# A change to a kernel

A Trainium2 kernel in raw Bass for eight cores. Each change is traced through the code before it is run; then its result is given, and at the end why.

## The inputs

From the reference program:

~~~python
D_MODEL = 1024
BATCH = 1
SEQ = 2048
DEPTH = 1
CHUNK = 64
HEAD_DIM = 64
N_HEADS_A = 8
KV_A = 2
GROUP_A = N_HEADS_A // KV_A
WINDOW = 128
WINDOW_CHUNKS = WINDOW // CHUNK
N_HEADS_B = 8
Q_BLOCK = 128
WIDTH_A = N_HEADS_A * HEAD_DIM
WIDTH_B = N_HEADS_B * HEAD_DIM
MIX_WIDTH = WIDTH_A + WIDTH_B
D_FF = ((8 * D_MODEL + 3 * 256 - 1) // (3 * 256)) * 256
SPLITS = (WIDTH_A, KV_A * HEAD_DIM, KV_A * HEAD_DIM, WIDTH_B, WIDTH_B, WIDTH_B, N_HEADS_B)
IN_COLS = sum(SPLITS)
EPS = 1e-6
ATTN_SCALE = HEAD_DIM ** -0.5
NEG_INF = -1e30
kernel_name = 'hybrid_swa_sink_fox_adaln_block'
_drawn_inputs = setup_inputs
def setup_inputs(seed: int = 0) -> dict:
    key = jax.random.key(seed)
    ks = jax.random.split(key, 16)
    nrm = jax.random.normal
    D = D_MODEL
    return {
        'x': nrm(ks[0], (BATCH, SEQ, D), jnp.float32),
        'c': nrm(ks[1], (BATCH, D), jnp.float32),
        'w_ada': nrm(ks[2], (DEPTH, D, 6 * D), jnp.float32) * D ** -0.5,
        'b_ada': 0.02 * nrm(ks[3], (DEPTH, 6 * D), jnp.float32),
        'g_norm_mix': 1.0 + 0.02 * nrm(ks[4], (DEPTH, D), jnp.float32),
        'w_in': nrm(ks[5], (DEPTH, D, IN_COLS), jnp.float32) * D ** -0.5,
        'b_forget': jax.random.uniform(ks[6], (DEPTH, N_HEADS_B), jnp.float32, 1.0, 4.0),
        'sinks': 0.5 * nrm(ks[7], (DEPTH, N_HEADS_A), jnp.float32),
        'g_grp_a': 1.0 + 0.02 * nrm(ks[8], (DEPTH, WIDTH_A), jnp.float32),
        'g_grp_b': 1.0 + 0.02 * nrm(ks[9], (DEPTH, WIDTH_B), jnp.float32),
        'w_out': nrm(ks[10], (DEPTH, MIX_WIDTH, D), jnp.float32) * MIX_WIDTH ** -0.5,
        'g_norm_ffn': 1.0 + 0.02 * nrm(ks[11], (DEPTH, D), jnp.float32),
        'w_gate_up': nrm(ks[12], (DEPTH, D, 2 * D_FF), jnp.float32) * D ** -0.5,
        'w_down': nrm(ks[13], (DEPTH, D_FF, D), jnp.float32) * D_FF ** -0.5,
        'g_final': 1.0 + 0.02 * nrm(ks[14], (D,), jnp.float32),
    }
def setup_inputs(seed=0):
    import zlib
    import numpy as np
    out = dict(_drawn_inputs(seed))
    spreads = {}
    factors = {'g_norm_mix': 4.794,
     'sinks': 8.0,
     'g_grp_a': 7.115,
     'g_grp_b': 7.728,
     'g_norm_ffn': 4.846,
     'g_final': 2.917}
    for name, (base, spread) in spreads.items():
        noise = np.random.default_rng([zlib.crc32(name.encode()), seed]).standard_normal(out[name].shape)
        drawn = base * np.exp(spread * noise) if base else spread * noise
        out[name] = __import__('jax').numpy.asarray(drawn.astype(out[name].dtype))
    for name, factor in factors.items():
        out[name] = (out[name] * factor).astype(out[name].dtype)
    return out
~~~

## The kernel

This version passes the check below. Parts that the changes do not touch are left out, as marked.

~~~python
from contextlib import ExitStack
import concourse.bass as bass
from concourse import mybir
from concourse.alu_op_type import AluOpType as ALU
F32 = mybir.dt.float32
F32R = mybir.dt.float32r
ACT = mybir.ActivationFunctionType
AXX = mybir.AxisListType.X
CORES = 8
P = 128
D = 1024
S = 2048
HD = 64
HA, KVA, HB = 8, 2, 8
GA = HA // KVA
WA, WB = HA * HD, HB * HD
DFF = 2816
EPS = 1e-6
SCALE = HD ** -0.5
INV_SCALE = 8.0
NEG = -1e30
DT = D // P
# ... lines 23 to 29 left out
OWN = 2 * P
GROUP = 4 * P
HALF = 2 * P
NG = S // GROUP
NPAIR = HB // 2
# ... lines 35 to 37 left out
V_BADA, V_GMIX, V_GFFN, V_GGRP = 0, 16, 24, 32
V_ROWS = 40
RAW, MISC = 3, 3
# ... lines 41 to 48 left out
        self.ones = self.sbuf("ones", [P, P])
        self.eps = self.sbuf("eps", [P, 1])
        self.cols = self.sbuf("cols", [P, V_ROWS])
        self.mod = self.sbuf("mod", [P, 48])
        self.c_act = self.sbuf("c_act", [P, DT])
        self.a_mix = self.sbuf("a_mix", [P, DT])
# ... lines 55 to 71 left out
class Plan:
    TILES_V = 6
    def __init__(self):
# ... lines 75 to 81 left out
        tick = {job: n for n, job in enumerate(self.dense)}
        base = [tick["v", g, 0, 0] for g in range(NG)]
        self.base = base
        self.units = [("a", 0, j, s) for j in range(4) for s in range(2)]
        at = [tick["va", 1] + u for u in range(8)]
# ... lines 87 to 133 left out
        NT = max(max(c_at), len(self.dense) - 1) + 2
        extra = {n: [] for n in range(NT)}
        loads = {n: [] for n in range(NT)}
        place = 0
        for n in range(3, len(U)):
            place = max(place, self.w_free[n] + 1)
            extra[place].append(("w", n))
            if n + RAW < len(U):
                loads[place + 1].append(("raw", n + RAW))
# ... lines 143 to 157 stand in the diff
            for i in range(2):
                extra[hl + i].append(("hl", n, i))
            if n + 2 < self.NH:
                loads[hl + 3].append(("x", n + 2))
        self.slot_free = {3: tick["va", 2], 4: tick["q", 7]}
# ... lines 163 to 170 stand in the diff
                if b + MISC < self.stats[-1][0] + 4:
# ... lines 172 to 179 stand in the diff
        self.gates_at = {base[g] + 6: g for g in range(NG)}
        for g in range(NG):
            extra[base[g] + 4].append(("fd", g))
# ... lines 183 to 190 left out
        for v, first in enumerate((base[0] + 9, base[1] + 4, base[2] + 8, base[3] + 3)):
            for i in range(DT):
                n = v * DT + i
                extra[first + i].append(("lp", n))
                if n + MISC < NLATE:
                    loads[first + i + 1].append(("late_in", n + MISC))
            self.late_sum_at[first + DT + 1] = v
# ... lines 198 to 204 stand in the diff
        out = []
        for k in range(NT):
            if 0 < k <= len(self.dense):
# ... lines 208 to 219 left out
            out += [("fa", g) for g in range(NG) if base[g] + 4 == k]
            out += [("logits", u) for u in range(self.NU) if at[u] == k]
# ... lines 222 to 228 stand in the diff
            elif item[0] == "C":
                self.acc.append(("c", item[1]))
# ... lines 231 to 240 left out
        self.A = {job: n for n, job in enumerate(self.acc)}
def stage_mix(k, d, y, gate_row, ahead, base):
    nc = k.nc
    plan = Plan()
    A, NU, units, dense = plan.A, plan.NU, plan.units, plan.dense
    NACC = 3
    NSLOT = 3
    N_ADA, ADA_RING = 2 * DT, 10
    top = [base]
    def at(name, shape, dt=F32, offset=None):
        size = 4
        for n in shape[1:]:
            size *= n
        if offset is None:
            offset = top[0]
            top[0] = -(-(offset + size) // 32) * 32
        return nc.alloc_sbuf_tensor_at(name, shape, dt, offset=offset)
    xs = [at(f"x_half{s}", [P, DT, HALF]) for s in range(2)]
# ... lines 259 to 264 stand in the diff
        h_lo.append(at(f"h_lo{s}", [P, DT, HALF], F32R))
    halo_hi = at("halo_hi", [P, DT, P], F32R, offset=h_at + 2 * DT * HALF * 4)
    halo_lo = at("halo_lo", [P, DT, P], F32R, offset=h_at + 2 * DT * HALF * 4 + DT * P * 4)
    q_b = at("q_b", [P, NPAIR, 2, OWN], F32R)
    acc0 = at("ada_sum", [P, 2 * D], offset=top[0])
    bias = [at(f"bias{s}", [P, 2, GROUP]) for s in range(3)]
# ... lines 271 to 275 left out
    ada = [at(f"ada{s}", [P, D], offset=v_at + s * D * 4) for s in range(ADA_RING)]
# ... lines 277 to 285 left out
    late = at("late_sum", [P, D], offset=a_at)
# ... lines 287 to 293 left out
    lsoft = at("forget_soft", [P, 4, HB])
    step = at("forget_step", [P, NG, HB])
# ... lines 296 to 302 stand in the diff
    with ExitStack() as st:
        acc = k.banks("p_acc", NACC, st)
        sc = k.banks("p_sc", 2, st)
# ... lines 306 to 312 stand in the diff
    ada_in, raw_in, x_in, st_in = k.sems("ada_in", ADA_RING), k.sems("raw_in", RAW), k.sems("x_in", 2), k.sems("st_in", MISC)
    bias_in, rr_in, late_in = k.sems("bias_in", 3), k.sems("rr_in", 2), k.sems("late_in", MISC)
    LAST_ST = plan.stats[-1][0] + 4
    a_view = d["w_ada"].rearrange("o (p t) n -> p (o t) n", t=DT)
    hi_jobs = [n for n, job in enumerate(plan.acc) if job[0] in ("q", "ka", "va", "v", "k")]
# ... lines 318 to 323 stand in the diff
            return halo_hi, halo_lo, w
        return h_hi[slot], h_lo[slot], w
# ... lines 326 to 366 left out
        cols = slice(x * HALF, (x + 1) * HALF)
        return bank[:, 0:HALF], k_b[p % 2][:, 0, cols], k_b[p % 2][:, 1, cols]
    M_AT, count = [], 0
# ... lines 370 to 372 left out
    D_AT, count = [], 0
# ... lines 374 to 389 left out
    with nc.Block() as block:
        @block.sync
        def _(sp):
            def load_x(n):
                kind, g, w, _ = plan.halves[n]
                src = d["x_halo"] if kind == "halo" else d["x_half"][0 if kind == "own" else n - 1]
                if n >= 2:
                    if n - 2 < plan.FAST:
                        sp.wait_ge(E["lo_f"], (n - 1) * DT)
                    else:
                        sp.wait_ge(E["h_lo_slow"], 2 * slow_index(n - 2) + 2)
                sp.dma_start(xs[n % 2][:, :, 0:w], src.rearrange("p (t n) -> p t n", t=DT)).then_inc(x_in[n % 2], 16)
# ... lines 402 to 408 stand in the diff
                sp.dma_start(raw[n % RAW][:, 0:DT * unit_width(n)], raw_src(n)).then_inc(raw_in[n % RAW], 16)
            def load_ada(s):
                if s >= ADA_RING:
                    sp.wait_ge(E["ada_acc"], s - ADA_RING + 1)
# ... lines 413 to 427 stand in the diff
                    sp.wait_ge(E["scaled"], 4 * DT)
                elif g == 4:
                    sp.wait_ge(E["t1"], 2)
                src = d["rs_rows"][g, 0:n, :].rearrange("n p -> (n p)").partition_broadcast(P)
                sp.dma_start(rr[g % 2][:, 0:n * P], src).then_inc(rr_in[g % 2], 16)
            def load_late(n):
                v, t = divmod(n, DT)
                if n >= MISC:
                    sp.wait_ge(E["late_acc"], n - MISC + 1)
                col = plan.LATE[v] * D
                sp.dma_start(misc[n % MISC][:, :], a_view[:, t, col:col + D]).then_inc(late_in[n % MISC], 16)
            def load_bias(u):
# ... lines 440 to 442 left out
                if kind == "a":
                    src, dst = d["band"][s, j], bias[u % 3][:, :, 0:2 * P]
                else:
                    src, dst = d["nf_rows"][g, 2 * j:2 * j + 2, :].partition_broadcast(P), bias[u % 3][:, :, :]
# ... lines 447 to 494 stand in the diff
                elif item[0] == "rsave":
                    save_rstd(item[1])
# ... lines 497 to 512 left out
                elif item[0] == "late0" or item[0] == "late1" and item[1] < 3:
# ... lines 514 to 516 left out
                    sp.dma_start(late[0:1, :], d["b_ada"][:, col:col + D]).then_inc(E["late_in_row"], 16)
                    if v == 0:
                        sp.wait_ge(E["sq_done"], LAST_ST)
                        for n in range(MISC):
                            load_late(n)
            sp.wait_ge(E["h_lo_slow"], 2 * (plan.NH - plan.FAST))
            sp.dma_start(ahead.raw0[:, 0:KG * D].rearrange("p (t c) -> p t c", c=D),
# ... lines 524 to 530 stand in the diff
                nc.gpsimd.tensor_tensor(w_lo[:, slot, :, 0:w], raw_part(n), f32(w_hi[:, slot, :, 0:w]), ALU.subtract)\
                  .then_inc(E["w_lo"], 1)
            smalls = [0]
            def small(instr):
                smalls[0] += 1
                instr.then_inc(E["pool_small"], 1)
            def after_small():
                pool.wait_ge(E["pool_small"], smalls[0])
            def variance(g):
                c0, n = plan.stats[g]
                pool.wait_ge(E["sq_done"], c0 + n)
                nc.gpsimd.tensor_scalar(var[:, c0:c0 + n], ss[:, c0:c0 + n], 1.0 / D, EPS, ALU.mult, ALU.add).then_inc(E["v_set"], 1)
# ... lines 543 to 550 stand in the diff
                after_small()
                small(nc.gpsimd.tensor_scalar(rt[:, c], rt[:, c], -0.5, 1.5, ALU.mult, ALU.add))
                after_small()
                nc.gpsimd.tensor_tensor(rstd[:, c], rstd[:, c], rt[:, c], ALU.mult).then_inc(E["rs_done"], 1)
            for n in range(3):
                low_w(n)
            for item in plan.items:
# ... lines 558 to 561 left out
                elif item[0] == "nw":
                    newton(item[1])
                elif item[0] == "t1":
# ... lines 565 to 571 stand in the diff
                    _, n, i = item
                    hh, hl, w = h_parts(n)
                    rows = slice(i * DT // 2, (i + 1) * DT // 2)
# ... lines 575 to 583 left out
                elif item[0] == "late0" or item[0] == "late1" and item[1] < 3:
# ... lines 585 to 587 left out
                    else:
                        last = ("l", v - 1, 0 if plan.LATE[v - 1] in (3, 4) else 1)
                        pool.wait_ge(E["job_free"], A[last] + 1)
                    nc.gpsimd.memset(late[:, :], 0.0).then_inc(E["late_cleared"], 1)
        @block.tensor
        def _(pe):
            def bank_of(n):
# ... lines 595 to 624 stand in the diff
                else:
                    pe.wait_ge(E["h_lo_slow"], 2 * slow_index(n) + 2)
# ... lines 627 to 735 left out
            def gates(g):
# ... lines 737 to 742 left out
                for b in range(4):
                    last = nc.tensor.matmul(bank[:, P:P + HB], k.ones[:, :], lg[:, 3 + b, :], start=b == 0, stop=b == 3)
                last.then_inc(E["job_done"], 1)
# ... lines 746 to 752 stand in the diff
                        nc.tensor.matmul(bank[:, :], k.ones[:, :], late[:, half * 512:(half + 1) * 512], start=True, stop=True)\
                          .then_inc(E["job_done"], 1)
            for item in plan.items:
                if item[0] == "job":
                    job(item[1])
                elif item[0] == "rt":
                    rows_of_rstd(item[1], bank_of(A["rt", item[1]])).then_inc(E["job_done"], 1)
# ... lines 760 to 772 left out
        def _(act):
            def square(b):
                act.wait_ge(st_in[b % MISC], load_count(b, MISC))
                nc.scalar.activation(misc[b % MISC][:, :], misc[b % MISC][:, :], ACT.Square, accum_out=ss[:, b:b + 1])\
# ... lines 777 to 785 stand in the diff
                act.wait_ge(raw_in[n % RAW], load_count(n, RAW))
                if plan.w_free[n] is not None:
                    act.wait_ge(E["job_done"], A[dense[plan.w_free[n]]] + 1)
                nc.scalar.activation(w_hi[:, slot, :, 0:w], raw_part(n), ACT.Copy).then_inc(E["w_hi"], 1)
            def high_fast(n, rows=range(DT)):
                hh, _, w = h_parts(n)
                if n in plan.slot_free:
                    act.wait_ge(E["job_done"], A[dense[plan.slot_free[n]]] + 1)
# ... lines 794 to 818 stand in the diff
                elif item[0] == "rs":
                    root(item[1])
# ... lines 821 to 827 stand in the diff
                    for t in range(2 * i, 2 * i + 2):
                        last = nc.scalar.activation(xs[n % 2][:, t, :], xs[n % 2][:, t, :], ACT.Identity, bias=k.mod[:, t:t + 1],
                                                    scale=k.a_mix[:, t:t + 1])
                    last.then_inc(E["h32"], 1)
                elif item[0] == "hl":
                    _, n, i = item
                    rows = slice(i * DT // 2, (i + 1) * DT // 2)
                    act.wait_ge(E["h32"], 4 * (slow_index(n) + 1))
                    act.wait_ge(E["job_done"], A[dense[plan.slot_free[n]]] + 1)
                    nc.scalar.activation(h_parts(n)[0][:, rows, :], xs[n % 2][:, rows, :], ACT.Copy).then_inc(E["h_hi_slow"], 1)
                elif item[0] == "ev":
                    n = A[dense[item[1]]]
                    src, hi, _ = job_out(dense[item[1]], acc[n % NACC])
                    readers_done(act, dense[item[1]])
                    act.wait_ge(E["job_done"], n + 1)
                    scale = -SCALE if dense[item[1]][0] == "q" else 1.0
# ... lines 844 to 851 left out
                elif item[0] == "exp":
# ... lines 853 to 859 left out
                    for hd in range(2):
                        nc.scalar.activation(prob[u % 2][:, hd, 0:w], prob[u % 2][:, hd, 0:w], ACT.Exp, bias=m_neg[:, u, hd:hd + 1],
                                             scale=-1.0, accum_out=dn[:, u, hd:hd + 1]).then_inc(E["e_done"], 1)
# ... lines 863 to 870 left out
                elif item[0] == "fa":
# ... lines 872 to 876 left out
                    nc.scalar.activation(lsoft[:, :, :], lsoft[:, :, :], ACT.Exp, scale=-1.0).then_inc(E["f_act"], 1)
                    act.wait_ge(E["f_act"], 3 * g + 2)
                    nc.scalar.activation(lsoft[:, :, :], lsoft[:, :, :], ACT.Ln, bias=1.0).then_inc(E["f_act"], 1)
        @block.vector
        def _(dve):
            smalls = [0]
            def small(instr):
                smalls[0] += 1
# ... lines 885 to 911 stand in the diff
            def low(n, t):
                hh, hl, w = h_parts(n)
                dve.wait_ge(E["hi_f"], n * DT + t + 1)
                nc.vector.scalar_tensor_tensor(hl[:, t, 0:w], xs[n % 2][:, t, 0:w], k.mod[:, t:t + 1], f32(hh[:, t, 0:w]),
                                               ALU.add, ALU.subtract).then_inc(E["lo_f"], 1)
            def h_fast(n, ts=range(DT)):
                for t in ts:
                    scale_rows(n, range(t, t + 1))
                    if t >= ts.start + 2:
                        low(n, t - 2)
                low(n, ts.stop - 2)
                low(n, ts.stop - 1)
            nc.vector.memset(k.ones[:, :], 1.0).then_inc(E["ones_set"], 1)
# ... lines 925 to 935 stand in the diff
                    nc.vector.tensor_scalar(acc0[:, cols], ada[s % ADA_RING][:, :], k.c_act[:, 0:1], None, ALU.mult)\
                      .then_inc(E["ada_acc"], 1)
                else:
                    dve.wait_ge(E["ada_acc"], s)
                    nc.vector.scalar_tensor_tensor(acc0[:, cols], ada[s % ADA_RING][:, :], k.c_act[:, s % DT:s % DT + 1], acc0[:, cols],
                                                   ALU.mult, ALU.add).then_inc(E["ada_acc"], 1)
                if s == 1:
# ... lines 943 to 977 stand in the diff
            def logits(u):
                kind, g, j, s = units[u]
# ... lines 980 to 986 left out
                else:
                    dve.wait_ge(bias_in[u % 3], load_count(u, 3))
                dve.wait_ge(E["s_done"], u + 1)
                lowest = m_neg if kind == "b" and g == 0 else least
                for hd in range(2):
                    last = nc.vector.tensor_tensor_reduce(out=prob[u % 2][:, hd, 0:w], in0=sc[hd][:, 0:w], in1=bias[u % 3][:, hd, 0:w],
# ... lines 993 to 998 stand in the diff
                    for hd in range(2):
                        last = nc.vector.tensor_scalar(m_neg[:, u, hd:hd + 1], least[:, u, hd:hd + 1], nsink[:, j, hd:hd + 1], None, ALU.min)
                    last.then_inc(E["m_ready"], 1)
                elif g:
                    v = plan.former[u]
                    dve.wait_ge(E["job_free"], A["g", g - 1] + 1)
# ... lines 1005 to 1022 left out
            def output(u):
# ... lines 1024 to 1047 left out
                    nc.vector.tensor_copy(both, bank[:, 0:2 * HD]).then_inc(E["job_free"], 1)
# ... lines 1049 to 1071 left out
                if last_group:
                    dve.wait_ge(E["job_free"], n + 1)
                    for hd in range(2):
                        part = y[:, s, col[hd]:col[hd] + HD]
# ... lines 1076 to 1083 left out
            def forget_bias(g):
                n = A["g", g]
                bank = acc[n % NACC]
                dve.wait_ge(E["job_done"], n + 1)
                if g:
                    dve.wait_ge(E["nf_saved"], 64 * g)
                nc.vector.tensor_copy(nf_sb[:, :], bank[0:HB * 4, 0:P]).then_inc(E["nf_ready"], 1)
# ... lines 1091 to 1097 stand in the diff
                    keep_rows(g, acc[A["rt", g] % NACC]).then_inc(E["job_free"], 1)
                elif item[0] == "ev":
                    job = dense[item[1]]
                    n = A[job]
                    src, hi, lo = job_out(job, acc[n % NACC])
# ... lines 1103 to 1107 left out
                        nc.vector.scalar_tensor_tensor(lo, src, -SCALE, f32(hi), ALU.mult, ALU.subtract).then_inc(E["job_free"], 1)
                    else:
                        nc.vector.tensor_sub(lo, src, f32(hi)).then_inc(E["job_free"], 1)
# ... lines 1111 to 1141 left out
                        nc.vector.tensor_copy(k.mod[:, vec * DT:(vec + 1) * DT], acc[n % NACC][:, 0:DT]).then_inc(E["job_free"], 1)
# ... lines 1143 to 1153 left out
def stage_output(k, d, y, gate_row, ahead):
# ... lines 1155 to 1157 left out
    NT = OWN // P
    HW = D // 2
# ... lines 1160 to 1172 left out
    QT = 4
    with ExitStack() as st:
# ... lines 1175 to 1187 left out
        ssq, root, inv = (k.sbuf("o_" + n, [P, 2 * NT], F32, st) for n in ("ssq", "root", "inv"))
        bank = k.banks("o_bank", NBANK, st)
        tp = k.banks("o_tp", 2, st)
        h_tmp = [bank[2 * NT + s][:, :].rearrange("p (t q) -> p t q", q=P) for s in range(2)]
        x_in, g_in = k.sem("o_x_in"), k.sem("o_g_in")
# ... lines 1193 to 1222 left out
        GROUPS = DT // QT
        TX, TA = NT * GROUPS, 2 * NT * GROUPS
# ... lines 1225 to 1227 left out
        with nc.Block() as block:
# ... lines 1229 to 1426 left out
            def _(dve):
# ... lines 1428 to 1515 left out
                for i in range(NT):
                    residual(i, gate_row[1], S_["down"], S_["scaled"], S_["x2"])
                    dve.wait_ge(S_["f_root"], i + 1)
                    nc.vector.reciprocal(inv[:, i:i + 1], root[:, i:i + 1]).then_inc(S_["f_inv"], 1)
# ... lines 1520 to 1526 stand in the diff
        d[name] = nc.dram_tensor(name, shape, F32, kind="Internal").ap()
    with ExitStack() as stack:
        k = Core(nc, stack)
        y = k.sbuf("y", [P, 2, D], F32, stack)
        base = nc.sbuf_base
# ... lines 1532 to 1538 left out
def _core_constants(core):
    import numpy as np
    own = _own(core)
# ... lines 1542 to 1550 left out
        at = np.arange(2 * P)[None, :]
# ... lines 1552 to 1564 left out
def _panels(w):
    import numpy as np
    head = lambda at, h: np.arange(at + h * HD, at + (h + 1) * HD)
    cols = [np.concatenate([head(QA0, j), head(QA0, j + NPAIR)]) for j in range(NPAIR)]
# ... lines 1569 to 1572 left out
    first = np.concatenate([np.arange(VB0, VB0 + 2 * P), np.arange(FG0, FG0 + HB)])
    lay = lambda c: w[:, c].reshape(DT, P, len(c)).transpose(1, 0, 2).reshape(P, DT * len(c))
    return {"w_pan": np.stack([lay(c) for c in cols]), "w_v01": np.stack([lay(first[0:WU]), lay(first[WU:])])}
def kernel(**inputs):
    import numpy as np
    import concourse.bacc as bacc
# ... lines 1579 to 1585 stand in the diff
    shared.update(_panels(np.asarray(inputs["w_in"])[0]))
    lay = lambda rows: rows.T.reshape(DT, P, len(rows)).transpose(1, 0, 2).reshape(P, DT * len(rows))
    in_maps = []
# ... lines 1589 to 1595 stand in the diff
    nc = bacc.Bacc("TRN2", target_bir_lowering=False, num_devices=1)
    d = {n[3:]: nc.dram_tensor(n, a.shape, mybir.dt.from_np(a.dtype), kind="ExternalInput").ap()
# ... lines 1598 to 1602 left out
    for core in range(CORES):
        out[_own(core)] = np.asarray(res.results[core]["out"]).reshape(2, P, D)
    return out.reshape(1, S, D)
~~~

## The check

Each version is built for the chip and then run in the instruction-level simulator with its race detector on. The run must end, and the outputs must be finite and agree with the reference within bounds. A version can fail by a data race, a semaphore race, a deadlock, NaN or inf, wrong values, a read of memory that it has not written, or a refusal by the build. The simulator fills memory that was never written with NaN and refuses most reads of bytes that still belong to an earlier tile.

## Change 1, to the kernel above

~~~diff
--- before.py
+++ after.py
@@ -143,15 +143,14 @@
         self.halves = [("own", 0, OWN, 2), ("halo", 0, P, 1)] + [("g", g, HALF, (2 * g + i) % 3) for g in range(NG) for i in range(2)]
         self.NH = len(self.halves)
         self.FAST = 4
-        for i in range(4):
-            extra[4 + i].append(("hf", 2, i))
-            extra[tick["va", 2] + 1 + i].append(("hf", 3, i))
-        own_free = tick["q", 7]
-        loads[tick["va", 2] + 1].append(("x", 4))
-        loads[own_free + 1].append(("x", 5))
-        for n, (t1, h32, hl) in {4: (own_free - 1, own_free, own_free + 4), 5: (base[0] + 5, base[0] + 6, base[0] + 15),
-                                 6: (base[0] + 8, base[0] + 10, base[1]), 7: (base[1] + 3, base[1] + 4, base[1] + 15),
-                                 8: (base[1] + 5, base[1] + 8, base[2]), 9: (base[2] + 2, base[2] + 3, base[2] + 15)}.items():
+        for i in range(2):
+            extra[9 + i].append(("hf", 2, i))
+            extra[11 + i].append(("hf", 3, i))
+        loads[11].append(("x", 4))
+        loads[13].append(("x", 5))
+        for n, (t1, h32, hl) in {4: (base[0] + 2, base[0] + 3, base[0] + 6), 5: (base[0] + 6, base[0] + 8, base[0] + 15),
+                                 6: (base[0] + 11, base[0] + 12, base[1]), 7: (base[1] + 5, base[1] + 6, base[1] + 15),
+                                 8: (base[1] + 8, base[1] + 10, base[2]), 9: (base[2] + 5, base[2] + 6, base[2] + 15)}.items():
             extra[t1].append(("t1", n))
             for i in range(4):
                 extra[h32 + i].append(("h32", n, i))
@@ -163,8 +162,8 @@
         for n in range(5, self.NH):
             hs = n - 2
             self.slot_free[n] = tick["k", (hs - 3) // 2, 3, (hs - 3) % 2]
-        self.stats = [(0, 3)] + [(3 + 4 * g, 4) for g in range(NG)]
-        for g, first in {2: 2, 3: 6, 4: base[0]}.items():
+        self.stats = [None] + [(4 * g, 4) for g in range(NG)]
+        for g, first in {1: 1, 2: 5, 3: 10, 4: base[0] + 2}.items():
             for i in range(4):
                 b = self.stats[g][0] + i
                 extra[first + i].append(("sq", b))
@@ -172,8 +171,7 @@
                     loads[first + i + 1].append(("st", b + MISC))
             extra[first + 4].append(("rs", g))
             extra[first + 5].append(("nw", g))
-        extra[0] += [("rs", 1), ("nw", 1)]
-        self.rt_at = {2: 1, 9: 2, 13: 3, base[0] + 8: 4}
+        self.rt_at = {8: 1, 12: 2, base[0] + 5: 3, base[0] + 9: 4}
         for t, g in self.rt_at.items():
             loads[t].append(("rsave", g))
             loads[t + 1].append(("rload", g))
@@ -198,7 +196,7 @@
             extra[first + DT + 1].append(("late1", v))
         for u in range(self.NU):
             kind, g = self.units[u][0:2]
-            when = at[u - 3] + 1 if u >= 3 else 0
+            when = at[u - 3] + 1 if u >= 3 else 4
             if kind == "b":
                 when = max(when, base[g] + 6)
             loads[when].append(("bias", u))
@@ -222,7 +220,7 @@
             out += [("exp", u) for u in range(self.NU) if at[u] == k - 1]
             out += extra[k] + loads[k]
         self.items = out
-        self.acc = ["tab", "scale", "shift", ("shift_end", 0), ("shift_end", 1)]
+        self.acc = ["tab", "scale", ("shift", 0), ("shift", 1)]
         for item in out:
             if item[0] == "job":
                 self.acc.append(self.dense[item[1]])
@@ -259,6 +257,9 @@
     rr = [at(f"rstd_rows{s}", [P, GROUP]) for s in range(2)]
     misc = [at(f"tokens{s}", [P, D]) for s in range(MISC)]
     h_at = top[0]
+    own_sq = at("own_squares", [P, DT, OWN], offset=h_at)
+    halo_sq = at("halo_squares", [P, DT, P], offset=h_at + DT * OWN * 4)
+    own_var, own_tmp = (at("own_" + n, [P, OWN + P], offset=h_at + s * (OWN + P) * 4) for s, n in enumerate(("var", "tmp")))
     h_hi, h_lo = [], []
     for s in range(3):
         h_hi.append(at(f"h_hi{s}", [P, DT, HALF], F32R))
@@ -296,7 +297,7 @@
     b_f = at("b_forget", [P, HB])
     sink, nsink = (at(n, [P, NPAIR, 2]) for n in ("sink", "sink_neg"))
     c_col = at("c_col", [P, DT])
-    ss, var, rstd, rt = (at("stat_" + n, [P, 20]) for n in ("sum", "var", "rstd", "tmp"))
+    ss, var, rstd, rt = (at("stat_" + n, [P, 16]) for n in ("sum", "var", "rstd", "tmp"))
     least, m_neg, diff, alpha, dn, den = (at("at_" + n, [P, NU, 2]) for n in ("least", "max_neg", "diff", "alpha", "den", "den_run"))
     rden = at("at_inv", [P, NU, 2])
     assert top[0] <= 229368, top[0]
@@ -306,7 +307,7 @@
         tp = k.banks("p_tp", 2, st)
         o = k.banks("p_o", 1, st)[0]
     one = lambda names: {n: k.sem(n) for n in names.split()}
-    E = one("c_in consts_in c_ready ones_set ada_acc mod_ready rt_done rs_ready "
+    E = one("c_in consts_in c_ready eps_set ones_set ada_acc mod_ready own_sq own_mean own_log own_root "
             "job_done job_hi job_free s_done l_done m_ready d_ready e_done alpha_ready t_done h_done lo_done p_done r_done "
             "w_hi w_lo small scaled hi_f lo_f t1 h32 h_hi_slow h_lo_slow sq_done v_set r_set rs_done ln_done rs_saved "
             "f_act logit_ready zero_set pool_small g_ready nf_ready nf_saved mask_in masked late_in_row late_cleared late_acc late_saved late_ready")
@@ -318,6 +319,7 @@
     HI = {n: i for i, n in enumerate(hi_jobs)}
     slow_index = lambda n: n - plan.FAST
     load_count = lambda n, ring: (n // ring + 1) * 16
+    rr_count = lambda g: (g + 1) // 2 * 16
     def h_parts(n):
         kind, g, w, slot = plan.halves[n]
         if kind == "halo":
@@ -402,7 +404,7 @@
             def load_st(b):
                 if b >= MISC:
                     sp.wait_ge(E["sq_done"], b - MISC + 1)
-                sp.dma_start(misc[b % MISC][:, :], d["x_tok"][b * P:(b + 1) * P, :]).then_inc(st_in[b % MISC], 16)
+                sp.dma_start(misc[b % MISC][:, :], d["x_tok"][OWN + b * P:OWN + (b + 1) * P, :]).then_inc(st_in[b % MISC], 16)
             def load_raw(n):
                 if n >= RAW:
                     sp.wait_ge(E["w_lo"], n - RAW + 1)
@@ -413,15 +415,12 @@
                 col = D if s < DT else 0
                 sp.dma_start(ada[s % ADA_RING][:, :], a_view[:, s % DT, col:col + D]).then_inc(ada_in[s % ADA_RING], 16)
             def save_rstd(g):
-                if g < 1:
-                    sp.wait_ge(E["rs_ready"], 1)
-                else:
-                    sp.wait_ge(E["job_free"], A["rt", g] + 1)
+                sp.wait_ge(E["job_free"], A["rt", g] + 1)
                 n = plan.stats[g][1]
                 sp.dma_start(d["rs_rows"][g, 0:n, :], rs_sb[0:n, :]).then_inc(E["rs_saved"], 16)
             def load_rstd(g):
                 n = plan.stats[g][1]
-                sp.wait_ge(E["rs_saved"], 16 * (g + 1))
+                sp.wait_ge(E["rs_saved"], 16 * g)
                 if g == 2:
                     sp.wait_ge(E["scaled"], 2 * DT)
                 elif g == 3:
@@ -447,48 +446,31 @@
                     sp.wait_ge(E["nf_saved"], 64 * (g + 1))
                 sp.dma_start(dst, src).then_inc(bias_in[u % 3], 16)
             consts = [(upto[:, :], d["upto"]), (halves[:, :], d["halves"]),
-                      (b_f[:, :], d["b_forget"].to_broadcast([P, HB])),
-                      (sink[:, :, :].rearrange("p j h -> p (j h)"), d["sinks"].to_broadcast([P, HA]))]
+                      (b_f[:, :], d["forget_rows"]), (sink[:, :, :].rearrange("p j h -> p (j h)"), d["sink_rows"])]
             sp.dma_start(c_col[:, :], d["c"].rearrange("o (p t) -> p (o t)", t=DT)).then_inc(E["c_in"], 16)
-            load_ada(0)
+            load_raw(0)
+            load_raw(1)
+            load_x(0)
+            load_x(1)
             sp.dma_start(table[:, :], d["vectors"]).then_inc(E["consts_in"], 16)
             sp.dma_start(k.ident[:, :], d["ident"]).then_inc(E["consts_in"], 16)
-            for s in range(1, 5):
+            for s in range(N_ADA):
                 load_ada(s)
-            for b in range(3):
-                load_st(b)
-            for s in range(5, 11):
-                load_ada(s)
-            load_x(0)
-            load_ada(11)
-            load_raw(0)
-            load_ada(12)
-            load_ada(13)
-            load_raw(1)
-            save_rstd(0)
-            load_ada(14)
-            load_rstd(0)
-            load_ada(15)
             load_raw(2)
-            load_x(1)
+            load_raw(3)
+            load_st(0)
+            load_raw(4)
+            load_st(1)
+            load_st(2)
             for dst, src in consts:
                 sp.dma_start(dst, src).then_inc(E["consts_in"], 16)
-            load_st(3)
-            load_st(4)
-            load_raw(3)
-            load_st(5)
-            load_raw(4)
+            load_raw(5)
             load_x(2)
-            load_st(6)
-            load_raw(5)
-            load_st(7)
-            load_st(8)
             load_x(3)
-            load_st(9)
             for item in plan.items:
                 if item[0] == "x" and item[1] >= 4:
                     load_x(item[1])
-                elif item[0] == "st" and item[1] >= 10:
+                elif item[0] == "st":
                     load_st(item[1])
                 elif item[0] == "raw" and item[1] >= 6:
                     load_raw(item[1])
@@ -524,7 +506,7 @@
                          d["w_out"].rearrange("o (t p) n -> p (o t) n", p=P)[:, 0:KG, :]).then_inc(ahead.raw_in, 16)
         @block.gpsimd
         def _(pool):
-            nc.gpsimd.memset(k.eps[:, :], EPS)
+            nc.gpsimd.memset(k.eps[:, :], EPS).then_inc(E["eps_set"], 1)
             def low_w(n):
                 slot, w = plan.wunits[n][1], unit_width(n)
                 pool.wait_ge(E["w_hi"], n + 1)
@@ -543,8 +525,8 @@
             def newton(g):
                 c0, n = plan.stats[g]
                 c = slice(c0, c0 + n)
-                pool.wait_ge(E["v_set"], g + 1)
-                pool.wait_ge(E["r_set"], g + 1)
+                pool.wait_ge(E["v_set"], g)
+                pool.wait_ge(E["r_set"], g)
                 small(nc.gpsimd.tensor_tensor(rt[:, c], rstd[:, c], rstd[:, c], ALU.mult))
                 after_small()
                 small(nc.gpsimd.tensor_tensor(rt[:, c], rt[:, c], var[:, c], ALU.mult))
@@ -565,7 +547,7 @@
                     n = item[1]
                     rows, g = rr_part(n)
                     pool.wait_ge(x_in[n % 2], load_count(n, 2))
-                    pool.wait_ge(rr_in[g % 2], load_count(g, 2))
+                    pool.wait_ge(rr_in[g % 2], rr_count(g))
                     nc.gpsimd.tensor_tensor(xs[n % 2][:, :, :], xs[n % 2][:, :, :],
                                             rows.unsqueeze(1).to_broadcast([P, DT, HALF]), ALU.mult).then_inc(E["t1"], 1)
                 elif item[0] == "hl":
@@ -595,30 +577,27 @@
                 if n >= NACC:
                     pe.wait_ge(E["job_free"], n - NACC + 1)
                 return acc[n % NACC]
-            def columns(n, w, count):
+            def columns(n, w, which):
                 bank = bank_of(n)
-                for i in range(count):
+                for i in which:
                     last = nc.tensor.matmul(bank[:, i:i + 1], w[:, i * P:(i + 1) * P], k.ones[:, 0:1], start=True, stop=True)
                 last.then_inc(E["job_done"], 1)
             def rows_of_rstd(g, bank):
                 c0, n = plan.stats[g]
-                pe.wait_ge(E["rs_done"], g + 1)
+                pe.wait_ge(E["rs_done"], g)
                 return nc.tensor.transpose(bank[0:n, 0:P], rstd[:, c0:c0 + n], k.ident[:, :])
             pe.wait_ge(E["consts_in"], 16 * 2)
             nc.tensor.transpose(acc[0][:, 0:V_ROWS], table[:, :], k.ident[0:V_ROWS, 0:V_ROWS]).then_inc(E["job_done"], 1)
-            pe.wait_ge(E["rs_done"], 1)
-            rows_of_rstd(0, tp[0]).then_inc(E["rt_done"], 1)
+            for n, (src, cols) in enumerate(((own_sq, slice(0, OWN)), (halo_sq, slice(OWN, OWN + P)))):
+                pe.wait_ge(E["own_sq"], n + 1)
+                for t in range(DT):
+                    last = nc.tensor.matmul(tp[0][:, cols], k.ones[:, :], src[:, t, :], start=t == 0, stop=t == DT - 1)
+            last.then_inc(E["own_mean"], 1)
             pe.wait_ge(E["ada_acc"], DT)
-            columns(A["scale"], acc0[:, D:2 * D], DT)
-            pe.wait_ge(E["ada_acc"], N_ADA - 1)
-            columns(A["shift"], acc0[:, 0:D], DT)
-            pe.wait_ge(ada_in[(N_ADA - 1) % ADA_RING], load_count(N_ADA - 1, ADA_RING))
+            columns(A["scale"], acc0[:, D:2 * D], range(DT))
+            pe.wait_ge(E["ada_acc"], N_ADA)
             for part in range(2):
-                bank = bank_of(A["shift_end", part])
-                for i in range(part * DT // 2, (part + 1) * DT // 2):
-                    last = nc.tensor.matmul(bank[:, i:i + 1], ada[(N_ADA - 1) % ADA_RING][:, i * P:(i + 1) * P],
-                                            k.c_act[:, DT - 1:DT], start=True, stop=True)
-                last.then_inc(E["job_done"], 1)
+                columns(A["shift", part], acc0[:, 0:D], range(part * DT // 2, (part + 1) * DT // 2))
             def h_ready(n):
                 if n < plan.FAST:
                     pe.wait_ge(E["lo_f"], (n + 1) * DT)
@@ -746,7 +725,7 @@
             def late_total(v):
                 pe.wait_ge(E["late_acc"], (v + 1) * DT)
                 if plan.LATE[v] in (3, 4):
-                    columns(A["l", v, 0], late, DT)
+                    columns(A["l", v, 0], late, range(DT))
                 else:
                     for half in range(2):
                         bank = bank_of(A["l", v, half])
@@ -777,9 +756,9 @@
                    .then_inc(E["sq_done"], 1)
             def root(g):
                 c0, n = plan.stats[g]
-                act.wait_ge(E["v_set"], g + 1)
+                act.wait_ge(E["v_set"], g)
                 nc.scalar.activation(rt[:, c0:c0 + n], var[:, c0:c0 + n], ACT.Ln).then_inc(E["ln_done"], 1)
-                act.wait_ge(E["ln_done"], g + 1)
+                act.wait_ge(E["ln_done"], g)
                 nc.scalar.activation(rstd[:, c0:c0 + n], rt[:, c0:c0 + n], ACT.Exp, scale=-0.5).then_inc(E["r_set"], 1)
             def high_w(n):
                 slot, w = plan.wunits[n][1], unit_width(n)
@@ -794,25 +773,27 @@
                 for t in rows:
                     act.wait_ge(E["scaled"], n * DT + t + 1)
                     if n == 0:
-                        act.wait_ge(E["job_free"], A["shift_end", t // (DT // 2)] + 1)
+                        act.wait_ge(E["job_free"], A["shift", t // (DT // 2)] + 1)
                     nc.scalar.activation(hh[:, t, 0:w], xs[n % 2][:, t, 0:w], ACT.Identity, bias=k.mod[:, t:t + 1])\
                        .then_inc(E["hi_f"], 1)
             nc.scalar.preload_act_table_set("silu_and_others")
             act.wait_ge(E["c_in"], 16)
             nc.scalar.activation(k.c_act[:, :], c_col[:, :], ACT.Silu).then_inc(E["c_ready"], 1)
             nc.scalar.preload_act_table_set("natural_log_exp_and_others")
-            for b in range(3):
-                square(b)
-            root(0)
             high_w(0)
             high_w(1)
+            for n, (dst, w) in enumerate(((own_sq, OWN), (halo_sq, P))):
+                act.wait_ge(x_in[n], 16)
+                nc.scalar.activation(dst[:, :, :], xs[n][:, :, 0:w], ACT.Square).then_inc(E["own_sq"], 1)
+            act.wait_ge(E["own_mean"], 1)
+            act.wait_ge(E["eps_set"], 1)
+            nc.scalar.activation(rr[0][:, 0:OWN + P], tp[0][:, 0:OWN + P], ACT.Ln, bias=k.eps[:, 0:1], scale=1.0 / D)\
+               .then_inc(E["own_log"], 1)
+            act.wait_ge(E["own_log"], 1)
+            nc.scalar.activation(rr[0][:, 0:OWN + P], rr[0][:, 0:OWN + P], ACT.Exp, scale=-0.5).then_inc(E["own_root"], 1)
+            high_fast(0)
             high_w(2)
-            high_fast(0)
-            square(3)
-            square(4)
             high_fast(1)
-            square(5)
-            square(6)
             for item in plan.items:
                 if item[0] == "sq":
                     square(item[1])
@@ -821,7 +802,7 @@
                 elif item[0] == "w":
                     high_w(item[1])
                 elif item[0] == "hf":
-                    high_fast(item[1], range(2 * item[2], 2 * item[2] + 2))
+                    high_fast(item[1], range(4 * item[2], 4 * item[2] + 4))
                 elif item[0] == "h32":
                     _, n, i = item
                     act.wait_ge(E["t1"], slow_index(n) + 1)
@@ -885,27 +866,13 @@
                 instr.then_inc(E["small"], 1)
             def after_small():
                 dve.wait_ge(E["small"], smalls[0])
-            def variance(g):
-                c0, n = plan.stats[g]
-                dve.wait_ge(E["sq_done"], c0 + n)
-                nc.vector.tensor_scalar(var[:, c0:c0 + n], ss[:, c0:c0 + n], 1.0 / D, EPS, ALU.mult, ALU.add).then_inc(E["v_set"], 1)
-            def newton(g):
-                c0, n = plan.stats[g]
-                c = slice(c0, c0 + n)
-                dve.wait_ge(E["r_set"], g + 1)
-                small(nc.vector.tensor_tensor(rt[:, c], rstd[:, c], rstd[:, c], ALU.mult))
-                after_small()
-                small(nc.vector.tensor_tensor(rt[:, c], rt[:, c], var[:, c], ALU.mult))
-                after_small()
-                small(nc.vector.tensor_scalar(rt[:, c], rt[:, c], -0.5, 1.5, ALU.mult, ALU.add))
-                after_small()
-                nc.vector.tensor_tensor(rstd[:, c], rstd[:, c], rt[:, c], ALU.mult).then_inc(E["rs_done"], 1)
             def scale_rows(n, ts):
                 w = h_parts(n)[2]
                 rows, g = rr_part(n)
                 x = xs[n % 2]
                 dve.wait_ge(x_in[n % 2], load_count(n, 2))
-                dve.wait_ge(rr_in[g % 2], load_count(g, 2))
+                if g:
+                    dve.wait_ge(rr_in[g % 2], rr_count(g))
                 for t in ts:
                     nc.vector.scalar_tensor_tensor(x[:, t, 0:w], x[:, t, 0:w], k.a_mix[:, t:t + 1], rows, ALU.mult, ALU.mult)\
                       .then_inc(E["scaled"], 1)
@@ -925,11 +892,34 @@
             nc.vector.memset(lg[:, 0:3, :], 0.0).then_inc(E["zero_set"], 1)
             def keep_rows(g, bank):
                 n = plan.stats[g][1]
-                if g:
-                    dve.wait_ge(E["rs_saved"], 16 * g)
+                if g > 1:
+                    dve.wait_ge(E["rs_saved"], 16 * (g - 1))
                 return nc.vector.tensor_copy(rs_sb[0:n, :], bank[0:n, 0:P])
+            def own_rstd():
+                cols = slice(0, OWN + P)
+                mean, v, t, r = tp[0][:, cols], own_var[:, :], own_tmp[:, :], rr[0][:, cols]
+                dve.wait_ge(E["own_mean"], 1)
+                dve.wait_ge(E["own_root"], 1)
+                small(nc.vector.tensor_scalar(v, mean, 1.0 / D, EPS, ALU.mult, ALU.add))
+                small(nc.vector.tensor_tensor(t, r, r, ALU.mult))
+                after_small()
+                small(nc.vector.tensor_tensor(t, t, v, ALU.mult))
+                after_small()
+                small(nc.vector.tensor_scalar(t, t, -0.5, 1.5, ALU.mult, ALU.add))
+                after_small()
+                small(nc.vector.tensor_tensor(r, r, t, ALU.mult))
+            def scale_vector():
+                dve.wait_ge(E["job_free"], 1)
+                dve.wait_ge(E["job_done"], A["scale"] + 1)
+                nc.vector.tensor_tensor(k.mod[:, DT:2 * DT], acc[A["scale"] % NACC][:, 0:DT],
+                                        k.cols[:, V_BADA + DT:V_BADA + 2 * DT], ALU.add).then_inc(E["job_free"], 1)
+                dve.wait_ge(E["job_free"], A["scale"] + 1)
+                nc.vector.scalar_tensor_tensor(k.a_mix[:, :], k.mod[:, DT:2 * DT], 1.0, k.cols[:, V_GMIX:V_GMIX + DT],
+                                               ALU.add, ALU.mult).then_inc(E["mod_ready"], 1)
+                dve.wait_ge(E["mod_ready"], 1)
+                after_small()
             dve.wait_ge(E["c_ready"], 1)
-            for s in range(N_ADA - 1):
+            for s in range(N_ADA):
                 cols = slice(D, 2 * D) if s < DT else slice(0, D)
                 dve.wait_ge(ada_in[s % ADA_RING], load_count(s, ADA_RING))
                 if s % DT == 0:
@@ -943,35 +933,20 @@
                     dve.wait_ge(E["job_done"], 1)
                     nc.vector.tensor_copy(k.cols[:, :], acc[0][:, 0:V_ROWS]).then_inc(E["job_free"], 1)
                 elif s == 5:
-                    variance(0)
-                elif s == 6:
-                    newton(0)
-                elif s == 7:
-                    dve.wait_ge(E["rt_done"], 1)
-                    keep_rows(0, tp[0]).then_inc(E["rs_ready"], 1)
-            dve.wait_ge(E["job_free"], 1)
-            b_cols = k.cols[:, V_BADA:V_BADA + 2 * DT]
-            dve.wait_ge(E["job_done"], A["scale"] + 1)
-            nc.vector.tensor_tensor(k.mod[:, DT:2 * DT], acc[A["scale"] % NACC][:, 0:DT], b_cols[:, DT:2 * DT], ALU.add)\
-              .then_inc(E["job_free"], 1)
-            dve.wait_ge(E["job_free"], A["scale"] + 1)
-            nc.vector.scalar_tensor_tensor(k.a_mix[:, :], k.mod[:, DT:2 * DT], 1.0, k.cols[:, V_GMIX:V_GMIX + DT], ALU.add, ALU.mult)\
-              .then_inc(E["mod_ready"], 1)
-            dve.wait_ge(E["mod_ready"], 1)
-            dve.wait_ge(E["job_done"], A["shift"] + 1)
-            nc.vector.tensor_tensor(k.mod[:, 0:DT], acc[A["shift"] % NACC][:, 0:DT], b_cols[:, 0:DT], ALU.add).then_inc(E["job_free"], 1)
-            scale_rows(0, range(DT))
+                    own_rstd()
+                elif s == DT + 2:
+                    scale_vector()
+                elif DT + 2 < s < N_ADA - 1:
+                    scale_rows(0, range(2 * (s - DT - 3), 2 * (s - DT - 2)))
             for part in range(2):
-                n, cols = A["shift_end", part], slice(part * DT // 2, (part + 1) * DT // 2)
+                n, cols = A["shift", part], slice(part * DT // 2, (part + 1) * DT // 2)
                 dve.wait_ge(E["job_done"], n + 1)
-                dve.wait_ge(E["job_free"], A["shift"] + 1)
-                nc.vector.tensor_tensor(k.mod[:, cols], acc[n % NACC][:, cols], k.mod[:, cols], ALU.add).then_inc(E["job_free"], 1)
+                nc.vector.tensor_tensor(k.mod[:, cols], acc[n % NACC][:, cols], k.cols[:, V_BADA + cols.start:V_BADA + cols.stop], ALU.add)\
+                  .then_inc(E["job_free"], 1)
                 dve.wait_ge(E["job_free"], n + 1)
                 for t in range(cols.start, cols.stop):
                     low(0, t)
             h_fast(1)
-            dve.wait_ge(E["consts_in"], 16 * 6)
-            small(nc.vector.tensor_scalar(nsink[:, :, :], sink[:, :, :], -1.0, None, ALU.mult))
             def head_cols(u):
                 kind, g, j, s = units[u]
                 return slice(2 * j, 2 * j + 2)
@@ -993,6 +968,9 @@
                                                           scale=1.0, scalar=-4 * NEG, op0=ALU.add, op1=ALU.min,
                                                           accum_out=lowest[:, u, hd:hd + 1])
                 last.then_inc(E["l_done"], 1)
+                if u == 0:
+                    dve.wait_ge(E["consts_in"], 16 * 6)
+                    small(nc.vector.tensor_scalar(nsink[:, :, :], sink[:, :, :], -1.0, None, ALU.mult))
                 if kind == "a":
                     after_small()
                     dve.wait_ge(E["l_done"], u + 1)
@@ -1091,7 +1069,7 @@
                 nc.vector.tensor_scalar(step[:, g, :], bank[:, P:P + HB], -1.0, None, ALU.mult).then_inc(E["job_free"], 1)
             for item in plan.items:
                 if item[0] == "hf":
-                    h_fast(item[1], range(2 * item[2], 2 * item[2] + 2))
+                    h_fast(item[1], range(4 * item[2], 4 * item[2] + 4))
                 elif item[0] == "rt":
                     g = item[1]
                     dve.wait_ge(E["job_done"], A["rt", g] + 1)
@@ -1520,7 +1498,7 @@
                     dve.wait_ge(S_["f_inv"], i + 1)
                     nc.vector.scalar_tensor_tensor(xn[:, i, :], x1[:, i, :], inv[:, i:i + 1], g_fin[:, :], ALU.mult, ALU.mult)\
                       .then_inc(S_["out"], 1)
-_WEIGHTS = ["c", "w_ada", "b_ada", "b_forget", "w_out", "w_gate_up", "w_down", "g_final"]
+_WEIGHTS = ["c", "w_ada", "b_ada", "w_out", "w_gate_up", "w_down", "g_final"]
 def build(nc, d):
     d = dict(d)
     for name, shape in (("rs_rows", (5, 4, P)), ("nf_rows", (NG, HB, GROUP))):
@@ -1579,7 +1557,9 @@
     from concourse.bass_utils import run_bass_kernel_spmd as run
     x = np.asarray(inputs["x"])[0].reshape(NB, P, D)
     shared = {n: np.ascontiguousarray(inputs[n]) for n in _WEIGHTS}
-    shared["sinks"] = np.ascontiguousarray(np.asarray(inputs["sinks"]).reshape(1, 2, NPAIR).transpose(0, 2, 1).reshape(1, HA))
+    every = lambda row: np.broadcast_to(row.reshape(1, -1), (P, row.size))
+    shared["sink_rows"] = every(np.asarray(inputs["sinks"]).reshape(2, NPAIR).T)
+    shared["forget_rows"] = every(np.asarray(inputs["b_forget"]))
     shared["vectors"] = np.concatenate([np.asarray(inputs[n]).reshape(-1)[:2 * D].reshape(-1, P) for n in
                                         ("b_ada", "g_norm_mix", "g_norm_ffn", "g_grp_a", "g_grp_b")])
     shared.update(_constants())
@@ -1589,7 +1569,7 @@
     for core in range(CORES):
         own = _own(core)
         halo = np.concatenate([x[b - 1, CHUNK:] if b else np.zeros((CHUNK, D), x.dtype) for b in own])
-        rows = np.concatenate([x[own].reshape(OWN, D), halo, x.reshape(S, D)])
+        rows = np.concatenate([x[own].reshape(OWN, D), x.reshape(S, D)])
         x_half = np.stack([lay(x[own].reshape(OWN, D))] + [lay(part) for part in x.reshape(S // HALF, HALF, D)])
         arrays = dict(shared, x_tok=rows, x_half=x_half, x_halo=np.ascontiguousarray(lay(halo)), **_core_constants(core))
         in_maps.append({"in_" + n: np.ascontiguousarray(a) for n, a in arrays.items()})
~~~

### Trace

**Step 1. The hunks in order.**
- Plan: `hf` moves to ticks 9–12 in halves of four rows; x 4 and x 5 load at 11 and 13; `t1`/`h32`/`hl` ticks move.
- `stats` becomes `[None]` plus four groups at 0, 4, 8, 12; `sq`, `rs`, `nw` and `rt_at` move.
- First bias loads go to tick 4; `acc` becomes `tab, scale, (shift,0), (shift,1)`.
- `own_sq`, `halo_sq`, `own_var`, `own_tmp` alias `h_at`; stat tiles shrink to 16 columns.
- Semaphores `eps_set`, `own_sq`, `own_mean`, `own_log`, `own_root` arrive; `rt_done`, `rs_ready` go; `rr_count` is added.
- SP: token offset, `save_rstd`, `load_rstd` and startup order change; constants come from host-broadcast rows.
- Pool: `eps_set`; counts drop by one.
- PE: 16 ones-matmuls into `tp[0]`; `columns` takes a range; shift is summed by ones-matmuls after all 16 adds.
- ACT: squares the x halves, Ln and Exp into `rr[0]`.
- DVE: `own_rstd`, `scale_vector`, new loop; `nsink` moves into `logits`.
- Host: new row inputs, and `x_tok` loses its halo.

**Step 2. Plan counts.** `stats[1]=(0,4)`, `stats[4]=(12,4)`. `sq` b=0..3 run at ticks 1..4, loads of b=3..6 at ticks 2..5. b=15 is loaded at base[0]+3 and squared at base[0]+5. `LAST_ST` is 16. `load_st(15)` reads rows 256+1920 to 256+2048 of 2304, in bounds. `variance(1)` waits 4 squares and is the first `v_set`, so `v_set >= g` matches. The same holds for `r_set`, `ln_done` and `rs_done`.

**Step 3. Is `rr_count` right?** g=1 uses `rr_in[1]` at 16, g=2 `rr_in[0]` at 16, g=3 `rr_in[1]` at 32, g=4 `rr_in[0]` at 32. Group 0 no longer has a DMA, and `if g:` skips its wait. `load_rstd(2)` overwrites `rr[0]` after `scaled >= 16`, which covers halves 0 and 1. `rs_saved >= 16*g` fits a first save by g=1. The counts agree.

**Step 4. Aliases at `h_at`.** `own_sq` covers bytes 0–8191, `halo_sq` 8192–12287, and `own_var`/`own_tmp` 0–3071. Half 0 uses slot 2 (from 32768) and the halo starts at 16384, so neither overlaps. Half 2 uses slot 0: ACT writes it after `scaled >= 17`, which DVE raises after `own_rstd` and its `after_small`. DVE writes `own_var` after `own_mean`, when PE has read the squares. These are ordered. Whether `table` or another hidden tile lies in that range cannot be seen.

**Step 5. The startup semaphores on SP.** Could later constants help meet `consts_in >= 32`? They are issued after `load_ada(15)`, which waits `ada_acc >= 6`. DVE reaches that only after `job_done >= 1` at s=1, which PE raises after its `consts_in` wait. So no. `load_raw(5)` waits `w_lo >= 3`, through `high_w(2)`, through `high_fast(0)`, through DVE, whose 16 ada loads are already issued. `load_x(2)` and `load_x(3)` wait `lo_f` 8 and 16, both met by `low(0,..)` and `h_fast(1)`. No cycle appears here. The bias loads over `acc0` follow those waits, hence follow the shift matmuls.

**Step 6. The DVE loop.** `scale_vector` at s=10 waits `job_done >= 2`; PE needs `ada_acc >= 8`, already given. s=11..14 scale rows (0,1), (2,3), (4,5), (6,7), giving `scaled` 8. PE's `(shift,1)` is job 3 in bank 0 and waits `job_free >= 1`, given at s=1. `high_fast(0)` waits `job_free` 3 and 4. In `own_rstd`, each read of a fresh result follows `after_small`, and only `mean` is a PSUM input.

**Step 7. PE's new matmuls, operand by operand.** The lines are `pe.wait_ge(E["own_sq"], n + 1)` and `nc.tensor.matmul(tp[0][:, cols], k.ones[:, :], src[:, t, :], ...)`. Columns 0–255 form a finished group before the second `first_mm` in the same bank; by the Trainium skill's PSUM page, that clears bits and not data, so the first sums stay. `src` is ordered by `own_sq`.

Who writes `k.ones`? DVE: `nc.vector.memset(k.ones[:, :], 1.0).then_inc(E["ones_set"], 1)`. Does PE wait on it? The PE body is printed from `def bank_of` through `def h_ready`. Before the first matmul it holds only `consts_in >= 32` and `own_sq >= 1`; the only instruction is the transpose of `table`, which reads `k.ident`.

**Step 8. Is the memset ordered through another engine?** `consts_in` comes from two DMAs that SP issues after `c_col`, `load_raw(0)`, `load_raw(1)`, `load_x(0)`, `load_x(1)`. None of these waits on anything, since n < RAW and n < 2. `own_sq` comes from ACT after `c_in`, `raw_in` and `x_in`, all raised by SP's DMAs, plus at most a `job_done` wait in `high_w`, which is PE's own count. DVE's first counts reach PE only at `pe.wait_ge(E["ada_acc"], DT)`, now after the new matmuls.

In the earlier version the first `k.ones` reader was `columns(A["scale"], ...)`, after that wait. The 16 new matmuls read `k.ones` ahead of it. No chain from memset to read exists, and the skill's overview says the engines run independently and order only through semaphores. Any hidden `ones_set` wait later in the PE program comes too late.

By time, the memset comes almost at once and the matmuls after DMAs and squares, so the numbers would probably come out right; the order is simply not enforced.

**Step 9. Remaining places.** `eps` is ordered by `eps_set` before ACT's Ln. `tp[0]` is read by ACT after `own_mean` and by DVE after `own_root`, so those two reads do not meet in the bank. PE's later use of `tp[0]` follows `ada_acc >= 16`, after `own_rstd`. `hf 3` at tick 11 waits for `va 2`; the tick of that job is left out. `nsink` waits for 96 and is read after `after_small`. Host rows have shape (128, 8), matching `sink` and `b_f`.

**Step 10. Weighing.** The counts, aliases and startup waits close. The unordered pair is DVE's write of `k.ones` against PE's read in the own-mean matmuls. It is present on every schedule, at the beginning of the run. A deadlock from hidden ticks is only possible and would come later. The forecast is that the race detector reports `k.ones`.

Verdict before the run: it fails with a data race (chance of passing: 7 in 100).

### Result

The version failed with a data race.

~~~text
RaceCondition: Single-core race (core 0)
READ(ones) without proper synchronization with prior op WRITE(ones) which is DVE instruction #1, but this READ is only synchronized with DVE instructions through #0.
Prior Instruction I-4914 : DVE Memset out=[dt.float32@ones_set:[[128, 128], [1, 128]]] mode=Const constant=1065353216  update:S[ones_set]++1
Current Instruction I-723 :  PE Matmult wait:S[own_sq]>=1 out=[dt.float32@p_tp0_set:[[512, 128], [1, 256]]] in=[dt.float32@own_squares_56_set:[[2048, 128], [1, 256]], dt.float32@ones_set:[[128, 128], [1, 128]]] start_tensor_calc=True stop_tensor_calc=False tile_size=(128, 128) tile_position=(0, 0) 
~~~

## Trying a fix

Steps 7 and 8 found this fault. The message's READ(ones) is PE Matmult I-723, waiting only `own_sq` >= 1 and writing `p_tp0_set`; the WRITE is DVE's Memset I-4914, instruction #1, raising `ones_set` to 1. PE is synchronized with DVE through #0, so it needs a wait on `ones_set` before that loop.

~~~diff
--- before.py
+++ after.py
@@ -589,4 +589,5 @@
             pe.wait_ge(E["consts_in"], 16 * 2)
             nc.tensor.transpose(acc[0][:, 0:V_ROWS], table[:, :], k.ident[0:V_ROWS, 0:V_ROWS]).then_inc(E["job_done"], 1)
+            pe.wait_ge(E["ones_set"], 1)
             for n, (src, cols) in enumerate(((own_sq, slice(0, OWN)), (halo_sq, slice(OWN, OWN + P)))):
                 pe.wait_ge(E["own_sq"], n + 1)
~~~

The wait puts PE after DVE's memset, which raises `ones_set` before DVE's first printed wait, `c_ready`, so no cycle arises. The count of 1 matches the single printed increment. Steps 3 to 6 found the other counts and the startup order sound. What remains is a second fault hidden behind this early report, such as an overlap at `h_at` with a left-out tile, or a tick of `hf` or `h32` that blocks. Chance of passing: 77 in 100.

The patched version passed the check.

The pass confirms that the report on `k.ones` is gone and that no further failure shows under the simulator; the patched version was not run on a chip. The patch cures the fault. `ones_set` is raised by the memset itself, so the wait adds no more order than the matmuls need, and every part of the change stays. The later printed PE readers of `k.ones` follow the same wait, so no other place needs mending.

## Why change 1 failed

The deciding rule is the Trainium skill's overview: engines run in parallel and order only through semaphores, and an unsynchronised access is a real hazard. In the passing kernel PE waited on `rs_done`, then counted by DVE's `newton(0)`, and on `ada_acc >= DT`, both raised after the memset. The change dropped the first wait and placed 16 readers ahead of the second. A chip lacks the order too: wrong sums would be unlikely but are not excluded; not run.

The trace in hindsight. Steps 7 and 8 decided it and hold. Step 8's account of the earlier order is incomplete: besides `ada_acc`, PE also waited there on `rs_done`. Left-out lines limited step 4 (`table` or another hidden tile), step 8 (a later `ones_set` wait) and step 9 (the tick of `va 2`). The patched version passed, so under the simulator those doubts, and the counts of steps 2, 3, 5 and 6, hide no further failure. The trace named no second fault.

To carry over. When a change moves a new reader of a constant tile to the front of an engine's program, or drops an early wait there, trace a semaphore chain from the write of that constant to the new first read, however early the write stands.
